# A change to a kernel

A Trainium2 kernel in Tile. Each change is traced through the code before it is run; then its result is given, and at the end why.

## The reference

~~~python
import jax, jax.numpy as jnp
from jax import lax
import numpy as np
D_MODEL = 2048
BATCH = 1
SEQ = 512
DEPTH = 1
CHUNK = 64
HEAD_DIM = 128
N_HEADS_SB = 8
N_HEADS_FOX = 8
W_SB = N_HEADS_SB * HEAD_DIM
W_FOX = N_HEADS_FOX * HEAD_DIM
MIX_WIDTH = W_SB + W_FOX
IN_COLS = 3 * W_SB + 3 * W_FOX + N_HEADS_FOX
D_FF = 4 * D_MODEL
Q_BLOCK = 128
EPS = 1e-6
kernel_name = "hybrid_stickbreaking_fox_block"
def rmsnorm(x, g):
    xf = x.astype(jnp.float32)
    var = jnp.mean(xf * xf, axis=-1, keepdims=True)
    return (xf * lax.rsqrt(var + EPS) * g.astype(jnp.float32)).astype(x.dtype)
def head_rmsnorm(o, g):
    of = o.astype(jnp.float32)
    of = of * lax.rsqrt(jnp.mean(of * of, axis=-1, keepdims=True) + EPS)
    b, h, s, d = o.shape
    of = jnp.transpose(of, (0, 2, 1, 3)).reshape(b, s, h * d)
    return (of * g.astype(jnp.float32)).astype(o.dtype)
def split_heads(t, n_heads):
    b, s, _ = t.shape
    return jnp.transpose(t.reshape(b, s, n_heads, HEAD_DIM), (0, 2, 1, 3))
def stick_breaking_attention(q, k, v):
    seq = q.shape[2]
    scale = HEAD_DIM ** -0.5
    outs = []
    for i in range(seq // Q_BLOCK):
        end = (i + 1) * Q_BLOCK
        qb = q[:, :, i * Q_BLOCK:end]
        kb = k[:, :, :end]
        vb = v[:, :, :end]
        z = jnp.einsum('bhqd,bhkd->bhqk', qb, kb).astype(jnp.float32) * scale
        t_pos = i * Q_BLOCK + jnp.arange(Q_BLOCK)
        s_pos = jnp.arange(end)
        causal = s_pos[None, :] < t_pos[:, None]
        log_beta = jax.nn.log_sigmoid(z)
        log_keep = jnp.where(causal, jax.nn.log_sigmoid(-z), 0.0)
        rest = lax.cumsum(log_keep, axis=3, reverse=True) - log_keep
        a = jnp.where(causal, jnp.exp(log_beta + rest), 0.0)
        outs.append(jnp.einsum('bhqk,bhkd->bhqd', a.astype(v.dtype), vb))
    return jnp.concatenate(outs, axis=2)
def forgetting_attention(q, k, v, log_f):
    seq = q.shape[2]
    scale = HEAD_DIM ** -0.5
    c = lax.cumsum(log_f.astype(jnp.float32), axis=2)
    outs = []
    for i in range(seq // Q_BLOCK):
        end = (i + 1) * Q_BLOCK
        qb = q[:, :, i * Q_BLOCK:end]
        kb = k[:, :, :end]
        vb = v[:, :, :end]
        z = jnp.einsum('bhqd,bhkd->bhqk', qb, kb).astype(jnp.float32) * scale
        z = z + c[:, :, i * Q_BLOCK:end, None] - c[:, :, None, :end]
        t_pos = i * Q_BLOCK + jnp.arange(Q_BLOCK)
        s_pos = jnp.arange(end)
        causal = s_pos[None, :] <= t_pos[:, None]
        p = jax.nn.softmax(jnp.where(causal, z, -jnp.inf), axis=-1)
        outs.append(jnp.einsum('bhqk,bhkd->bhqd', p.astype(v.dtype), vb))
    return jnp.concatenate(outs, axis=2)
def setup_inputs(seed: int = 0) -> dict:
    key = jax.random.key(seed)
    ks = jax.random.split(key, 12)
    f32 = jnp.float32
    x = jax.random.normal(ks[0], (BATCH, SEQ, D_MODEL), f32)
    g_attn = 1.0 + 0.05 * jax.random.normal(ks[1], (DEPTH, D_MODEL), f32)
    w_in = jax.random.normal(ks[2], (DEPTH, D_MODEL, IN_COLS), f32) * D_MODEL ** -0.5
    b_f = jax.random.uniform(ks[3], (DEPTH, N_HEADS_FOX), f32, 1.0, 4.0)
    g_out_sb = 1.0 + 0.05 * jax.random.normal(ks[4], (DEPTH, W_SB), f32)
    g_out_fox = 1.0 + 0.05 * jax.random.normal(ks[5], (DEPTH, W_FOX), f32)
    w_out = jax.random.normal(ks[6], (DEPTH, MIX_WIDTH, D_MODEL), f32) * MIX_WIDTH ** -0.5
    g_mlp = 1.0 + 0.05 * jax.random.normal(ks[7], (DEPTH, D_MODEL), f32)
    w_up = jax.random.normal(ks[8], (DEPTH, D_MODEL, D_FF), f32) * D_MODEL ** -0.5
    w_down = jax.random.normal(ks[9], (DEPTH, D_FF, D_MODEL), f32) * D_FF ** -0.5
    g_final = 1.0 + 0.05 * jax.random.normal(ks[10], (D_MODEL,), f32)
    return {"x": x, "g_attn": g_attn, "w_in": w_in, "b_f": b_f,
            "g_out_sb": g_out_sb, "g_out_fox": g_out_fox, "w_out": w_out,
            "g_mlp": g_mlp, "w_up": w_up, "w_down": w_down, "g_final": g_final}
def reference(x, g_attn, w_in, b_f, g_out_sb, g_out_fox, w_out, g_mlp, w_up, w_down, g_final):
    o0 = 3 * W_SB
    o1 = o0 + 3 * W_FOX
    for l in range(DEPTH):
        h = rmsnorm(x, g_attn[l])
        proj = jnp.einsum('bsd,de->bse', h, w_in[l])
        qa = split_heads(proj[..., 0:W_SB], N_HEADS_SB)
        ka = split_heads(proj[..., W_SB:2 * W_SB], N_HEADS_SB)
        va = split_heads(proj[..., 2 * W_SB:o0], N_HEADS_SB)
        qf = split_heads(proj[..., o0:o0 + W_FOX], N_HEADS_FOX)
        kf = split_heads(proj[..., o0 + W_FOX:o0 + 2 * W_FOX], N_HEADS_FOX)
        vf = split_heads(proj[..., o0 + 2 * W_FOX:o1], N_HEADS_FOX)
        f_logit = proj[..., o1:].astype(jnp.float32) + b_f[l].astype(jnp.float32)
        log_f = jnp.transpose(jax.nn.log_sigmoid(f_logit), (0, 2, 1))
        o_sb = stick_breaking_attention(qa, ka, va)
        o_fox = forgetting_attention(qf, kf, vf, log_f)
        mixed = jnp.concatenate([head_rmsnorm(o_sb, g_out_sb[l]),
                                 head_rmsnorm(o_fox, g_out_fox[l])], axis=-1)
        x = x + jnp.einsum('bse,ed->bsd', mixed, w_out[l])
        h2 = rmsnorm(x, g_mlp[l])
        u = jax.nn.relu(jnp.einsum('bsd,df->bsf', h2, w_up[l]))
        x = x + jnp.einsum('bsf,fd->bsd', u * u, w_down[l])
    return rmsnorm(x, g_final)
_drawn_inputs = setup_inputs
def setup_inputs(seed=0):
    import zlib
    import numpy as np
    out = dict(_drawn_inputs(seed))
    spreads = {}
    factors = {}
    for name, (base, spread) in spreads.items():
        noise = np.random.default_rng([zlib.crc32(name.encode()), seed]).standard_normal(out[name].shape)
        drawn = base * np.exp(spread * noise) if base else spread * noise
        out[name] = __import__('jax').numpy.asarray(drawn.astype(out[name].dtype))
    for name, factor in factors.items():
        out[name] = (out[name] * factor).astype(out[name].dtype)
    return out
~~~

## The kernel

This version passes the check below. Parts that the changes do not touch are left out, as marked.

~~~python
from contextlib import ExitStack
import concourse.bass as bass
import concourse.tile as tile
from concourse import mybir
from concourse._compat import with_exitstack
from concourse.masks import make_identity
F32 = mybir.dt.float32
F32R = mybir.dt.float32r
AF = mybir.ActivationFunctionType
ALU = mybir.AluOpType
PSUM = bass.MemoryType.PSUM
P = 128
NT = 512
TB = NT // P
D = 2048
KC = D // P
NH = 8
DFF = 4 * D
EPS = 1e-6
SCALE = P ** -0.5
NEG = -1.0e30
WSB = NH * P
O1 = 6 * WSB
NU = DFF // P // 2
OFF_Q = [896, 1024, 512, 0]
OFF_T = [0, 512, 1024, 896]
@with_exitstack
def block_kernel(ctx, tc, x, g_attn, w_in, b_f, g_out_sb, g_out_fox, w_out, g_mlp, w_up, w_down, g_final, y):
    nc = tc.nc
    pe, act, dve, pool, sp = nc.tensor, nc.scalar, nc.vector, nc.gpsimd, nc.sync
# ... lines 31 to 33 left out
    cp = ctx.enter_context(tc.tile_pool(name="const", bufs=1))
    wp = ctx.enter_context(tc.tile_pool(name="w", bufs=3))
    cp.tile([P, 96], F32, name="pad0")
    pad = ctx.enter_context(tc.tile_pool(name="pad", bufs=1, side="right"))
    pad.tile([P, 120], F32, name="pad2")
    up_cm = tc.tile_pool(name="u", bufs=1, side="right")
    up = up_cm.__enter__()
    dp = ctx.enter_context(tc.tile_pool(name="dp", bufs=1, space=bass.MemoryType.DRAM))
    acc_cm = tc.tile_pool(name="acc", bufs=4, space=PSUM)
    acc = acc_cm.__enter__()
    lows = [None]
    def split(hi, lo, src, scale=None):
        if scale is None:
            ins = act.copy(hi, src)
            lows[0] = dve.tensor_tensor(lo, src, hi.bitcast(F32), op=ALU.subtract)
        else:
            ins = act.mul(hi, src, scale)
            dve.scalar_tensor_tensor(lo, src, scale, hi.bitcast(F32), op0=ALU.mult, op1=ALU.subtract)
        return ins
    def hi_lo(n):
        return [wp.tile([P, 2 * NT], F32R, tag=f"w{c}", name=f"w{c}")[:, :n] for c in "hl"]
    def load_w(src, a, b):
        raw = wp.tile([P, a, b], F32, tag="wraw", name="wraw")
        src = src if isinstance(src, list) else [src]
        for i, r in enumerate(src):
            n = b // len(src)
            sp.dma_start(raw[:, :, i * n:(i + 1) * n], r)
        out = []
        per = min(a, 2 * NT // b)
        for i in range(0, a, per):
            hi, lo = (w.rearrange("p (a b) -> p a b", a=per) for w in hi_lo(per * b))
            split(hi, lo, raw[:, i:i + per, :])
            out += [(hi[:, j, :], lo[:, j, :]) for j in range(per)]
        return out
    def mm3(out, sh, sl, mh, ml, first, last):
        pe.matmul(out, sh, mh, start=first, stop=False, skip_group_check=True)
        pe.matmul(out, sh, ml, start=False, stop=False, skip_group_check=True)
        pe.matmul(out, sl, mh, start=False, stop=last, skip_group_check=True)
    def rsqrt(out, v, a, b):
        act.activation(a, v, AF.Ln)
        act.activation(a, a, AF.Exp, scale=-0.5)
        dve.scalar_tensor_tensor(b, a, -0.5, v, op0=ALU.mult, op1=ALU.mult)
        dve.tensor_tensor(b, b, a, op=ALU.mult)
        dve.scalar_tensor_tensor(out, b, 1.5, a, op0=ALU.add, op1=ALU.mult)
    def row_rstd(ss, name):
        v = cp.tile([P, TB], F32, name=name + "v")
        dve.tensor_reduce(v, ss, axis=mybir.AxisListType.X, op=ALU.add)
        dve.tensor_scalar(v, v, 1.0 / D, EPS, op0=ALU.mult, op1=ALU.add)
        a = cp.tile([P, TB], F32, name=name + "a")
        b = cp.tile([P, TB], F32, name=name + "b")
        rsqrt(v, v, a, b)
        return v
    def along_free(trp, r, wide):
        for t in range(TB):
            dve.tensor_copy(wide[:, t * P:(t + 1) * P], r[:, t:t + 1].to_broadcast([P, P]))
        ps = trp.tile([P, NT], F32, tag="tr", name="trb")
        for t in range(TB):
            pe.transpose(ps[:, t * P:(t + 1) * P], wide[:, t * P:(t + 1) * P], ident)
        return ps
    def u_tile(c):
        return tuple(up.tile([P, NT], F32R, tag=f"u{p}{c}", name=f"u{p}") for p in "hl")
    ident = cp.tile([P, P], F32, name="ident")
    make_identity(nc, ident)
    g_rows = cp.tile([KC, P], F32, name="g_rows")
    act.dma_start(g_rows, g_attn[0].rearrange("(h p) -> h p", p=P))
    act.preload_act_table_set("natural_log_exp_and_others")
    g_in = cp.tile([P, KC], F32, name="g_in")
    g_rest = cp.tile([P, KC + 2 * NH], F32, name="g_rest")
    g_up, g_sb, g_fx = g_rest[:, :KC], g_rest[:, KC:KC + NH], g_rest[:, KC + NH:]
    bf = cp.tile([P, NH], F32, name="bf")
    cp.tile([P, 16], F32, name="pad1")
    ss1 = cp.tile([P, TB, 4], F32, name="ss1")[:, :, :2]
    ss2 = cp.tile([P, TB, 4], F32, name="ss2")
    ss3 = cp.tile([P, TB, 4], F32, name="ss3")
    mixp_cm = tc.tile_pool(name="mix", bufs=1, side="right")
    mixp = mixp_cm.__enter__()
    mixed = mixp.tile([P, 2 * NH, NT], F32, name="mixed")
    with (
        tc.tile_pool(name="hp", bufs=1) as hp,
        tc.tile_pool(name="att", bufs=1, side="right") as at,
    ):
        utri = at.tile([P, P], F32R, name="utri")
        onesr = at.tile([P, P], F32R, name="onesr")
        hH = hp.tile([P, KC, NT], F32R, name="hH")
        hL = hp.tile([P, KC, NT], F32R, name="hL")
        xq = x.rearrange("(t p) c -> p t c", p=P)
        def transpose_x(k, trp):
            c, i = divmod(k, 4)
            ps = trp.tile([P, NT], F32, tag="tr", name="tr")
            for t in range(TB):
                pe.transpose(ps[:, t * P:(t + 1) * P], mixed[:, 4 * c + t, i * P:(i + 1) * P], ident)
            return split(hH[:, k, :], hL[:, k, :], ps, g_in[:, k:k + 1])
        def accumulate_v(c0, m, steps, prepare=None, more=None):
            per = NT // m
            banks = [acc.tile([P, NT], F32, tag="acc", name="accv") for _ in range(2 if more is not None else TB // per)]
            if more is not None:
                banks += [more.tile([P, NT], F32, tag="more", name="accm") for _ in range(2)]
# ... lines 131 to 144 left out
        def take_v(ps, pairs=1):
            vs = [tuple(at.tile([P, TB, 2 * P], F32R, tag=f"v{c}", name=f"v{c}", bufs=3) for c in "hl") for _ in range(pairs)]
            for t in range(TB):
                for i, (vh, vl) in enumerate(vs):
                    split(vh[:, t, :], vl[:, t, :], ps[t][:, i * 2 * P:(i + 1) * 2 * P], r1[:, t:t + 1])
            return vs
        def project_q(c0, c, rb):
            ps = acc.tile([P, NT], F32, tag="acc", name="accq")
# ... lines 153 to 158 left out
            f = at.tile([P, NT], F32, tag="uh4", name="qf")
# ... lines 160 to 163 left out
        def wide(name, dt=F32):
            return at.tile([P, 1280], dt, tag=name, name=name)
        def scores(q, k):
            s = atp.tile([P, 1536], F32, tag="s", name="s")
            for i in (3, 2, 0, 1):
                n = (i + 1) * P
                qs = slice(i * P, (i + 1) * P)
                mm3(s[:, OFF_Q[i]:OFF_Q[i] + n], q[0][:, qs], q[1][:, qs], k[0][:, :n], k[1][:, :n], i != 0, True)
            return s[:, :1280]
        def rows(w):
            return [w[:, OFF_Q[i]:OFF_Q[i] + (i + 1) * P] for i in range(TB)]
        def causal(w, op, fill):
            for d, n in ((w[:, P:1280].rearrange("p (a b) -> p a b", b=384)[:, :, 256:], 3), (w[:, 896:1024], 1)):
                pool.affine_select(out=d, in_=d, compare_op=op, fill=fill, base=0,
                                   pattern=[[0, n], [-1, P]] if n > 1 else [[-1, P]], channel_multiplier=1)
        def weigh(h, v, hc, w, gv, left=2):
            pt = atp.tile([P, 1536], F32, tag="s", name="pt")
# ... lines 181 to 187 left out
            if left == 0:
                oq = atp.tile([P, 1536], F32, tag="s", name="oq")
                o, q = oq[:, :NT], oq[:, NT:2 * NT]
            else:
                o, q = atp.tile([P, NT], F32, tag="o", name="o"), None
# ... lines 193 to 196 left out
            if left == 0:
                os_, ra = (at.tile([P, NT], F32, name=f"{c}_last") for c in ("os", "ra"))
            else:
                os_ = at.tile([P, NT], F32, tag="ul4", name="os")
                ra = at.tile([P, NT], F32, tag="uh5", name="ra")
            if left == 1:
                n1 = at.tile([P, 2 * NT], F32, tag="vh", name="n1", bufs=3)
                n2 = at.tile([P, 2 * NT], F32R, tag="vl", name="n2", bufs=3)
# ... lines 205 to 211 left out
            if q is None:
                q = atp.tile([P, NT], F32, tag="o", name="ssq")
# ... lines 214 to 232 left out
        def attend_fox(h, v, hc, q, k):
            ck = atp.tile([P, NT], F32, tag="o", name="ck")
            pe.matmul(ck, nsel[:, h, :], ckT, start=True, stop=True)
            cb = at.tile([P, NT], F32, tag="ul5", name="cb")
# ... lines 237 to 242 left out
            ml = at.tile([P, P], F32, tag="ml", name="ml")
# ... lines 244 to 255 left out
        def v_columns(h):
            return 2 * WSB + h * P if h < NH else o0 + 2 * WSB + (h - NH) * P
        with tc.tile_pool(name="tr0", bufs=2, space=PSUM) as trp:
            def columns(out, v, n):
                ps = trp.tile([P, NT], F32, tag="tr", name="trg")
                pe.transpose(ps[:, :n], v, ident[:n, :n])
                dve.tensor_copy(out, ps[:, :n])
            def column_vectors(out, *rows):
                n = sum(r.shape[0] for r in rows)
                v = at.tile([n, P], F32, tag="rows", name="rows")
                i = 0
                for r in rows:
                    act.dma_start(v[i:i + r.shape[0], :], r)
                    i += r.shape[0]
                columns(out, v, n)
            X_AT = {0: 1, 1: 1, 2: 2, 4: 2, 6: 2, 8: 4, 12: 4}
# ... lines 272 to 290 left out
            psr = along_free(trp, r1, at.tile([P, NT], F32, tag="uh4", name="rw"))
            rb = at.tile([P, NT], F32, name="rb")
            rbq = at.tile([P, NT], F32, name="rbq")
            act.copy(rb, psr)
            act.mul(rbq, psr, SCALE)
            s = at.tile([P, P], F32, tag="uh5", name="tri")
# ... lines 297 to 299 left out
            one = at.tile([P, P], F32, tag="ul5", name="one")
            pool.memset(one, 1.0)
            dve.tensor_copy(onesr, one)
            nsel = at.tile([2 * NH, NH, P], F32R, name="nsel")
# ... lines 304 to 309 left out
        with tc.tile_pool(name="attp", bufs=1, space=PSUM) as atp:
            fl = at.tile([P, TB, NH], F32, name="fl")
            chl = at.tile([P, TB, 2 * NH], F32, name="chl")
            cr = at.tile([P, TB, NH], F32R, name="cr")
            cq = at.tile([P, TB, NH], F32, name="cq")
            lf = at.tile([P, TB, 2 * NH], F32R, name="lf")
            fe = at.tile([P, TB, NH], F32, name="fe")
# ... lines 317 to 324 left out
            cps = atp.tile([P, TB, 2 * NH], F32, tag="o", name="cps")
# ... lines 326 to 334 left out
            cT = atp.tile([2 * NH, NT], F32, tag="o", name="cT")
            for t in range(TB):
                pe.transpose(cT[:, t * P:(t + 1) * P], chl[:, t, :], ident)
            ckT = at.tile([2 * NH, NT], F32R, name="ckT")
            act.copy(ckT, cT)
            for n in range(0, 2 * NH, 2):
                def project(i):
                    h = order[n + i]
                    e = (o0 if h >= NH else 0) + h % NH * P
                    return project_q(e, 2 * i, rbq), project_q(e + WSB, 2 * i + 1, rb)
                def attend(i, qk):
                    h = order[n + i]
                    with tc.high_priority():
                        (attend_fox if h >= NH else attend_sb)(h % NH, v, i, *qk)
# ... lines 349 to 357 left out
    form = ctx.enter_context(tc.tile_pool(name="form", bufs=1, reuse_waits="tile"))
    F = {p: tuple(form.tile([P, KC // 2, 2 * P], F32R, tag=f"f{c}{p}", name=f"f{c}{p}") for c in "hl") for p in range(1, 8)}
    xp_cm = tc.tile_pool(name="xp", bufs=1, reuse_waits="tile")
    xp = xp_cm.__enter__()
    trp_cm = tc.tile_pool(name="tr1", bufs=4, space=PSUM, reuse_waits="tile")
    trp = trp_cm.__enter__()
    xd = [dp.tile([P, TB, NT], F32, name=f"xd{n}") for n in range(4)]
    def a_form(p, c, out):
        a11, a21, a12, a22 = (c[:, :, i, j:j + 2 * P] for i in range(2) for j in (0, 2 * P))
        if p == 5:
            dve.tensor_tensor(a22, a21, a22, op=ALU.add)
        if p == 6:
            dve.tensor_tensor(a22, a22, a11, op=ALU.subtract)
        if p == 7:
            dve.tensor_tensor(a21, a11, a21, op=ALU.subtract)
        if p == 3:
            dve.tensor_tensor(a12, a12, a22, op=ALU.subtract)
        split(*out, {1: a11, 2: a12, 5: a22, 6: a22, 4: a22, 7: a21, 3: a12}[p])
    A_ORDER = (1, 4, 5, 6, 2, 7, 3)
    for n in range(4):
        ns = slice(n * NT, (n + 1) * NT)
        ps = [acc.tile([P, NT], F32, tag="acc", name="acco") for _ in range(TB)]
        x2 = xp.tile([P, TB, NT], F32, tag="x2", name="x2")
        for k0 in range(0, 2 * NH, 2):
# ... lines 382 to 389 left out
            for t in range(TB):
                ts = slice(t * P, (t + 1) * P)
                for i in range(2):
                    mm3(ps[t], ms[i][0][:, ts], ms[i][1][:, ts], *w[i], k0 + i == 0, k0 + i == 2 * NH - 1)
        for t in range(TB):
            dve.tensor_tensor(x2[:, t, :], x2[:, t, :], ps[t], op=ALU.add)
            junk = xp.tile([P, NT], F32, tag="junk", name="junk")
            act.activation(junk, x2[:, t, :], AF.Square, accum_out=ss2[:, t, n:n + 1])
        hr = xp.tile([P, 2, 2, NT], F32, tag="hr", name="hr")
        for i in range(4):
            tr = trp.tile([P, NT], F32, tag="tr", name="tr1")
            for t in range(TB):
                pe.transpose(tr[:, t * P:(t + 1) * P], x2[:, t, i * P:(i + 1) * P], ident)
            k = 4 * n + i
            act.mul(hr[:, i // 2, i % 2, :], tr, g_up[:, k:k + 1])
        sp.dma_start(xd[n], x2)
        for p in A_ORDER:
            a_form(p, hr, [f[:, 2 * n:2 * n + 2, :] for f in F[p]])
    mixp_cm.__exit__(None, None, None)
    up_cm.__exit__(None, None, None)
    xp_cm.__exit__(None, None, None)
    trp_cm.__exit__(None, None, None)
    acc_cm.__exit__(None, None, None)
    v2 = cp.tile([P, TB], F32, name="v2")
    dve.tensor_reduce(v2, ss2, axis=mybir.AxisListType.X, op=ALU.add)
    dve.tensor_scalar(v2, v2, 1.0 / D, EPS, op0=ALU.mult, op1=ALU.add)
    ev = cp.tile([P, TB], F32, name="ev")
    dve.scalar_tensor_tensor(ev, v2, EPS, v2, op0=ALU.mult, op1=ALU.mult)
    rw = ctx.enter_context(tc.tile_pool(name="rw", bufs=5, side="right", reuse_waits="tile"))
    sg_cm = tc.tile_pool(name="sg", bufs=2, reuse_waits="tile")
    sg = sg_cm.__enter__()
    ups_cm = tc.tile_pool(name="ups", bufs=1, space=PSUM, reuse_waits="tile")
    ups = ups_cm.__enter__()
    GROUPS = [(0, 2)] + [(u, 4) for u in range(2, NU - 2, 4)]
    ufd = {}
    for u0, n in GROUPS:
        t_ = {p: dp.tile([P, 2, n, 2 * P], F32, name=f"ufd{p}_{u0}") for p in range(1, 8)}
        for j in range(0, n, 2):
            ufd[u0 + j] = {p: t_[p][:, :, j:j + 2, :] for p in t_}
            ufd[u0, n] = t_
    usd = [dp.tile([P, 2, 2, NT], F32, name=f"usd{u}") for u in range(2)]
    class Unit:
        def __init__(self, u):
            self.u = u
            cols = slice(2 * u * P, 2 * (u + 1) * P)
            rows_ = w_up.rearrange("(a i p) f -> i p a f", i=2, p=P)
            if u == 0:
                self.b = [[wp.tile([P, KC // 2, P], F32, tag="wraw", name="wq") for _ in range(2)] for _ in range(1)]
                for j in range(2):
                    sp.dma_start(self.b[0][j], rows_[0][:, :, j * P:(j + 1) * P])
            else:
                self.b = []
            for i in range(len(self.b), 2):
                raw = rw.tile([P, KC // 2, 2 * P], F32, tag="rw", name="wu")
                sp.dma_start(raw, rows_[i][:, :, cols])
                self.b.append([raw[:, :, j * P:(j + 1) * P] for j in range(2)])
            self.A, self.B, self.C = (ups.tile([P, NT], F32, tag=c, name=f"ps{c}", bufs=n)[:, :2 * P]
                                      for c, n in (("a", 3), ("b", 2), ("c", 3)))
            if u % 2 == 0:
                hidden[0] = sg.tile([P, 2, 2, NT], F32, tag="c", name="c")
            self.pair = hidden[0]
            self.c = hidden[0][:, u % 2]
        def product(self, p):
            (b11, b12), (b21, b22) = self.b
            if p == 5:
                dve.tensor_tensor(b11, b12, b11, op=ALU.subtract)
            if p == 6:
                dve.tensor_tensor(b11, b22, b11, op=ALU.subtract)
            if p == 4:
                dve.tensor_tensor(b21, b21, b11, op=ALU.subtract)
            if p == 7:
                dve.tensor_tensor(b12, b22, b12, op=ALU.subtract)
            hi, lo = (w.rearrange("p (a b) -> p a b", b=P) for w in hi_lo(2 * NT))
            split(hi, lo, {1: b11, 2: b21, 5: b11, 6: b11, 4: b21, 7: b12, 3: b22}[p])
            ps = {1: self.A, 6: self.A, 7: self.A, 4: self.A, 2: self.B, 5: self.C, 3: self.C}[p]
            for a in range(KC // 2):
                mm3(ps, hi[:, a, :], lo[:, a, :], F[p][0][:, a, :], F[p][1][:, a, :], a == 0 and p in (1, 2, 5), a == KC // 2 - 1)
            t1, t2 = slice(0, 2 * P), slice(2 * P, NT)
            if p in (1, 6, 7):
                self.m = sg.tile([P, 2 * P], F32, tag=f"m{p}", name=f"s{p}")
                act.copy(self.m, self.A)
                if p == 6:
                    self.m6 = self.m
                if p == 1:
                    self.m1 = self.m
            if p == 7:
                dve.tensor_tensor(self.c[:, 1, t2], self.m, self.C, op=ALU.add)
            if p == 2:
                dve.tensor_tensor(self.c[:, 0, t1], self.m1, self.B, op=ALU.add)
            if p == 4:
                act.copy(self.c[:, 0, t2], self.A)
            if p == 3:
                dve.tensor_tensor(self.c[:, 1, t1], self.m6, self.C, op=ALU.add)
                act.activation(self.c, self.c, AF.Relu)
                act.activation(self.c, self.c, AF.Square)
    def store_form(p, c, dst):
        st = sg.tile([P, 2, 2, 2 * P], F32R, tag="st", name="st")
        a_form(p, c, (st[:, 0], st[:, 1]))
        sp.dma_start(dst, st.bitcast(F32))
    hidden = {}
    todo = []
    old = None
    for u in range(NU + 1):
        new = Unit(u) if u < NU else None
        for who, p in ((new, 1), (old, 4), (new, 5), (new, 6), (old, 3), (new, 2), (new, 7)):
            if who is None:
                continue
            who.product(p)
            if todo:
                store_form(*todo.pop(0))
            if p == 3 and who.u % 2 == 1 and who.u < NU - 2:
                todo += [(q, who.pair, ufd[who.u - 1][q]) for q in A_ORDER]
        old = new
    for u in range(2):
        for h in range(2):
            st = sg.tile([P, 2, NT], F32R, tag="st", name="su")
            split(st[:, 0], st[:, 1], hidden[0][:, u, h])
            sp.dma_start(usd[u][:, :, h, :], st.bitcast(F32))
    sg_cm.__exit__(None, None, None)
    ups_cm.__exit__(None, None, None)
    SUM_AT = {2: 1, 4: 5, 7: 6, 3: 2, 5: 7, 6: 4}
    UF_AT = {1: 1, 2: 5, 5: 6, 6: 2, 4: 7, 7: 4, 3: 3}
    ORDER = (1, 2, 5, 6, 4, 7, 3)
    QUADS = [[2, 3], [4, 7]]
    M = {p: form.tile([P, 2, 2, NT], F32, tag=f"fl{SUM_AT[p]}", name=f"m{p}") for p in SUM_AT}
    def x2(t, n):
        return M[QUADS[t // 2][n // 2]][:, t % 2, n % 2, :]
    sp_ = ctx.enter_context(tc.tile_pool(name="spare", bufs=1, reuse_waits="tile"))
    dps_cm = tc.tile_pool(name="dps", bufs=2, space=PSUM, reuse_waits="tile")
    dps = dps_cm.__enter__()
    mps_cm = tc.tile_pool(name="mps", bufs=1, space=PSUM, reuse_waits="tile")
    mps = mps_cm.__enter__()
    M1 = [mps.tile([P, 2, NT], F32, name=f"m1{db}") for db in range(2)]
    uf = {}
    def load_uf(p, group):
        uf[p] = form.tile([P, 2, group[1], 2 * P], F32R, tag=f"fh{UF_AT[p]}", name=f"uf{p}")
        sp.dma_start(uf[p].bitcast(F32), ufd[group][p])
    def load_b(group, db):
        u0, n = group
        rows_ = w_down[2 * u0 * P:2 * (u0 + n) * P].rearrange("(u s p) c -> s p u c", s=2, p=P)
        b = []
        for j in range(2):
            for s in range(2):
                t_ = rw.tile([P, n, NT], F32, tag="rw", name="wd")
                c0 = j * 2 * NT + db * NT
                sp.dma_start(t_, rows_[s][:, :, c0:c0 + NT])
                b.append(t_)
        return b
    def product(p, b, db, n, first):
        b11, b21, b12, b22 = b
        if p == 5:
            dve.tensor_tensor(b11, b12, b11, op=ALU.subtract)
        if p == 6:
            dve.tensor_tensor(b11, b22, b11, op=ALU.subtract)
        if p == 4:
            dve.tensor_tensor(b21, b21, b11, op=ALU.subtract)
        if p == 7:
            dve.tensor_tensor(b12, b22, b12, op=ALU.subtract)
        src = {1: b11, 2: b21, 5: b11, 6: b11, 4: b21, 7: b12, 3: b22}[p]
        ps = M1[db] if p == 1 else dps.tile([P, 2, NT], F32, tag="dps", name="accd")
        for u0 in range(0, n, 2):
            hi, lo = (w.rearrange("p (a b) -> p a b", a=2) for w in hi_lo(2 * NT))
            split(hi, lo, src[:, u0:u0 + 2, :])
            for t in range(2):
                ts = slice(t * P, (t + 1) * P)
                for u in range(2):
                    mm3(ps[:, t, :], uf[p][:, 0, u0 + u, ts], uf[p][:, 1, u0 + u, ts], hi[:, u, :], lo[:, u, :],
                        u0 + u == 0 and (first or p != 1), u0 + u == n - 1)
        if p == 1:
            return
        if first and p in (5, 6):
            act.copy(M[p][:, :, db, :], ps)
        else:
            dve.tensor_tensor(M[p][:, :, db, :], M[p][:, :, db, :], ps, op=ALU.add)
    for p in ORDER:
        load_uf(p, GROUPS[0])
    for p, t0, j in ((2, 0, 0), (4, 1, 0), (7, 1, 1), (3, 0, 1)):
        for db in range(2):
            sp.dma_start(M[p][:, :, db, :], xd[2 * j + db][:, 2 * t0:2 * t0 + 2, :])
        for t in range(2):
            act.mul(M[p][:, t], M[p][:, t], v2[:, 2 * t0 + t:2 * t0 + t + 1])
    dve.tensor_tensor(M[4], M[4], M[7], op=ALU.subtract)
    ws, us, late = {}, [None, None], []
    def last_weights(n, at_):
        raw = rw.tile([P, 4, NT], F32, tag="rw", name="wl")
        f = 2 * (NU - 2)
        sp.dma_start(raw, w_down[f * P:(f + 4) * P, n * NT:(n + 1) * NT].rearrange("(a p) c -> p a c", p=P))
        for u in range(2):
            t_ = at_[u]([P, 2, 2, NT], f"ws{n}_{u}")
            ws[n, u] = (t_[:, 0], t_[:, 1])
            split(t_[:, 0], t_[:, 1], raw[:, 2 * u:2 * u + 2, :])
    def in_form(p):
        return lambda shape, name: form.tile(shape, F32R, tag=f"fh{UF_AT[p]}", name=name)
    def in_spare(tag):
        return lambda shape, name: sp_.tile(shape, F32R, tag=tag, name=name)
    def last_hidden(u, at_):
        t_ = at_([P, 2, 2, NT], f"us{u}")
        sp.dma_start(t_.bitcast(F32), usd[u])
        us[u] = (t_[:, 0], t_[:, 1])
    for g, group in enumerate(GROUPS):
        for db in range(2):
            if g == len(GROUPS) - 1 and db == 1:
                last_hidden(0, in_spare("us0"))
                last_weights(0, [in_spare("ws0"), in_spare("ws1")])
            b = load_b(group, db)
            for p in ORDER:
                product(p, b, db, group[1], g == 0)
                if db == 1 and g < len(GROUPS) - 1:
                    load_uf(p, GROUPS[g + 1])
    last_low = lows[0]
    last_hidden(1, in_form(1))
    def closing(db, *sums):
        for o, a, b_ in sums:
            dve.tensor_tensor(*(M1[db] if i == 1 else M[i][:, :, db, :] for i in (o, a, b_)), op=ALU.add)
    def last_product(t, n, pool_, tag):
        ts = slice(t * P, (t + 1) * P)
        ps = pool_.tile([P, NT], F32, tag=tag, name="acce")
        for i in range(4):
            wh, wl = ws[n, i // 2]
            mm3(ps, *(h[:, i % 2, ts] for h in us[i // 2]), wh[:, i % 2, :], wl[:, i % 2, :], i == 0, i == 3)
        ins = dve.tensor_tensor(x2(t, n), x2(t, n), ps, op=ALU.add)
        junk = sp_.tile([P, NT], F32, tag="junk", name="junk3")
        act.activation(junk, x2(t, n), AF.Square, accum_out=ss3[:, t, n:n + 1])
        if (t, n) != (TB - 1, 3):
            pool.tensor_tensor(x2(t, n), x2(t, n), gf[:, n * NT:(n + 1) * NT], op=ALU.mult)
        return ins
    def last_row(t):
        v, a, b_ = (cp.tile([P, 1], F32, name=f"{c}3{t}") for c in "vab")
# ... lines 618 to 633 left out
        else:
# ... lines 635 to 637 left out
            dve.tensor_scalar(x2(t, 2), x2(t, 2), v, None, op0=ALU.mult)
            for n, q in ((0, sp), (3, act), (2, sp), (1, act)):
                q.dma_start(rows_[:, n * NT:(n + 1) * NT], x2(t, n))
    with tc.issue_after(last_low.ins):
        last_weights(1, [in_form(2), in_form(5)])
        for db in range(2):
            closing(db, (2, 2, 1), (6, 6, 1))
        for n in (2, 3):
            closing(n - 2, (3, 3, 6), (3, 3, 5))
            last_weights(n, [in_form(6), in_form(4)] if n == 2 else [in_form(7), in_form(3)])
    mps_cm.__exit__(None, None, None)
    dps_cm.__exit__(None, None, None)
    tps = ctx.enter_context(tc.tile_pool(name="tps", bufs=4, space=PSUM, reuse_waits="tile"))
    acc = ctx.enter_context(tc.tile_pool(name="acc2", bufs=4, space=PSUM, reuse_waits="tile"))
    gf = form.tile([P, D], F32, tag="fl3", name="gf")
# ... lines 653 to 657 left out
    for db in range(2):
# ... lines 659 to 666 left out
_INS = ["x", "g_attn", "w_in", "b_f", "g_out_sb", "g_out_fox", "w_out", "g_mlp", "w_up", "w_down", "g_final"]
_OUTS = [((1, 512, 2048), "float32")]
def kernel(**inputs):
# ... lines 670 to 676 left out
    for name in _INS:
        a = _np.ascontiguousarray(inputs[name])
        arrays[f"in_{name}_dram"] = a
        args.append(nc.dram_tensor(f"in_{name}_dram", a.shape, _mybir.dt.from_np(a.dtype), kind="ExternalInput").ap())
    for i, (shape, dtype) in enumerate(_OUTS):
        dt = _mybir.dt.from_np(_np.dtype(dtype))
        args.append(nc.dram_tensor(f"out_{i}_dram", shape, dt, kind="ExternalOutput").ap())
# ... lines 684 to 689 left out
~~~

## The check

Each version is built for the chip and then run in the instruction-level simulator with its race detector on. The run must end, and the outputs must be finite and agree with the reference within bounds. A version can fail by a data race, a semaphore race, a deadlock, NaN or inf, wrong values, a read of memory that it has not written, or a refusal by the build. The simulator fills memory that was never written with NaN and refuses most reads of bytes that still belong to an earlier tile. Tile gives a tile its slot at its first write; tiles of one tag take their slots in the order in which the code first writes them, while other ready work may be reordered; a deadlock over slots is found when the kernel is built.

## Change 1, to the kernel above

~~~diff
--- before.py
+++ after.py
@@ -50,7 +50,12 @@
             ins = act.mul(hi, src, scale)
             dve.scalar_tensor_tensor(lo, src, scale, hi.bitcast(F32), op0=ALU.mult, op1=ALU.subtract)
         return ins
+    more_parts, turn = [], [0]
     def hi_lo(n):
+        turn[0] += 1
+        i = turn[0] % (3 + len(more_parts))
+        if i >= 3:
+            return [w[:, :n] for w in more_parts[i - 3]()]
         return [wp.tile([P, 2 * NT], F32R, tag=f"w{c}", name=f"w{c}")[:, :n] for c in "hl"]
     def load_w(src, a, b):
         raw = wp.tile([P, a, b], F32, tag="wraw", name="wraw")
@@ -357,22 +362,24 @@
                     attend(i, qk[i])
     form = ctx.enter_context(tc.tile_pool(name="form", bufs=1, reuse_waits="tile"))
     F = {p: tuple(form.tile([P, KC // 2, 2 * P], F32R, tag=f"f{c}{p}", name=f"f{c}{p}") for c in "hl") for p in range(1, 8)}
+    sm = ctx.enter_context(tc.tile_pool(name="sm", bufs=2, reuse_waits="tile"))
     xp_cm = tc.tile_pool(name="xp", bufs=1, reuse_waits="tile")
     xp = xp_cm.__enter__()
     trp_cm = tc.tile_pool(name="tr1", bufs=4, space=PSUM, reuse_waits="tile")
     trp = trp_cm.__enter__()
     xd = [dp.tile([P, TB, NT], F32, name=f"xd{n}") for n in range(4)]
-    def a_form(p, c, out):
+    def a_form(p, c, out, s=None):
         a11, a21, a12, a22 = (c[:, :, i, j:j + 2 * P] for i in range(2) for j in (0, 2 * P))
+        s = a22 if s is None else s
         if p == 5:
-            dve.tensor_tensor(a22, a21, a22, op=ALU.add)
+            dve.tensor_tensor(s, a21, a22, op=ALU.add)
         if p == 6:
-            dve.tensor_tensor(a22, a22, a11, op=ALU.subtract)
+            dve.tensor_tensor(s, s, a11, op=ALU.subtract)
         if p == 7:
             dve.tensor_tensor(a21, a11, a21, op=ALU.subtract)
         if p == 3:
-            dve.tensor_tensor(a12, a12, a22, op=ALU.subtract)
-        split(*out, {1: a11, 2: a12, 5: a22, 6: a22, 4: a22, 7: a21, 3: a12}[p])
+            dve.tensor_tensor(a12, a12, s, op=ALU.subtract)
+        split(*out, {1: a11, 2: a12, 5: s, 6: s, 4: a22, 7: a21, 3: a12}[p])
     A_ORDER = (1, 4, 5, 6, 2, 7, 3)
     for n in range(4):
         ns = slice(n * NT, (n + 1) * NT)
@@ -393,8 +400,6 @@
                     mm3(ps[t], ms[i][0][:, ts], ms[i][1][:, ts], *w[i], k0 + i == 0, k0 + i == 2 * NH - 1)
         for t in range(TB):
             dve.tensor_tensor(x2[:, t, :], x2[:, t, :], ps[t], op=ALU.add)
-            junk = xp.tile([P, NT], F32, tag="junk", name="junk")
-            act.activation(junk, x2[:, t, :], AF.Square, accum_out=ss2[:, t, n:n + 1])
         hr = xp.tile([P, 2, 2, NT], F32, tag="hr", name="hr")
         for i in range(4):
             tr = trp.tile([P, NT], F32, tag="tr", name="tr1")
@@ -403,30 +408,30 @@
             k = 4 * n + i
             act.mul(hr[:, i // 2, i % 2, :], tr, g_up[:, k:k + 1])
         sp.dma_start(xd[n], x2)
-        for p in A_ORDER:
-            a_form(p, hr, [f[:, 2 * n:2 * n + 2, :] for f in F[p]])
+        s12 = xp.tile([P, 2, 2 * P], F32, tag="s12", name="s12")
+        for p in (1, 5, 6, 2, 7, 4, 3):
+            if n == 3 and p == 4:
+                break
+            a_form(p, hr, [f[:, 2 * n:2 * n + 2, :] for f in F[p]], s12)
+        for t in range(TB):
+            junk = xp.tile([P, NT], F32, tag="junk", name="junk")
+            act.activation(junk, x2[:, t, :], AF.Square, accum_out=ss2[:, t, n:n + 1])
     mixp_cm.__exit__(None, None, None)
     up_cm.__exit__(None, None, None)
-    xp_cm.__exit__(None, None, None)
     trp_cm.__exit__(None, None, None)
     acc_cm.__exit__(None, None, None)
-    v2 = cp.tile([P, TB], F32, name="v2")
-    dve.tensor_reduce(v2, ss2, axis=mybir.AxisListType.X, op=ALU.add)
-    dve.tensor_scalar(v2, v2, 1.0 / D, EPS, op0=ALU.mult, op1=ALU.add)
-    ev = cp.tile([P, TB], F32, name="ev")
-    dve.scalar_tensor_tensor(ev, v2, EPS, v2, op0=ALU.mult, op1=ALU.mult)
     rw = ctx.enter_context(tc.tile_pool(name="rw", bufs=5, side="right", reuse_waits="tile"))
-    sg_cm = tc.tile_pool(name="sg", bufs=2, reuse_waits="tile")
-    sg = sg_cm.__enter__()
-    ups_cm = tc.tile_pool(name="ups", bufs=1, space=PSUM, reuse_waits="tile")
+    ups_cm = tc.tile_pool(name="ups", bufs=2, space=PSUM, reuse_waits="tile")
     ups = ups_cm.__enter__()
-    GROUPS = [(0, 2)] + [(u, 4) for u in range(2, NU - 2, 4)]
-    ufd = {}
+    mps_cm = tc.tile_pool(name="mps", bufs=1, space=PSUM, side="right", reuse_waits="tile")
+    mps = mps_cm.__enter__()
+    M1 = [mps.tile([P, 2, NT], F32, name="m1_0")]
+    GROUPS = [(0, 3), (3, 3)] + [(u, 4) for u in range(6, NU - 2, 4)]
+    ufd, at_unit = {}, {}
     for u0, n in GROUPS:
-        t_ = {p: dp.tile([P, 2, n, 2 * P], F32, name=f"ufd{p}_{u0}") for p in range(1, 8)}
-        for j in range(0, n, 2):
-            ufd[u0 + j] = {p: t_[p][:, :, j:j + 2, :] for p in t_}
-            ufd[u0, n] = t_
+        ufd[u0, n] = {p: dp.tile([P, 2, n, 2 * P], F32, name=f"ufd{p}_{u0}") for p in range(1, 8)}
+        for j in range(n):
+            at_unit[u0 + j] = (u0, n), j
     usd = [dp.tile([P, 2, 2, NT], F32, name=f"usd{u}") for u in range(2)]
     class Unit:
         def __init__(self, u):
@@ -443,13 +448,13 @@
                 raw = rw.tile([P, KC // 2, 2 * P], F32, tag="rw", name="wu")
                 sp.dma_start(raw, rows_[i][:, :, cols])
                 self.b.append([raw[:, :, j * P:(j + 1) * P] for j in range(2)])
-            self.A, self.B, self.C = (ups.tile([P, NT], F32, tag=c, name=f"ps{c}", bufs=n)[:, :2 * P]
-                                      for c, n in (("a", 3), ("b", 2), ("c", 3)))
-            if u % 2 == 0:
-                hidden[0] = sg.tile([P, 2, 2, NT], F32, tag="c", name="c")
-            self.pair = hidden[0]
-            self.c = hidden[0][:, u % 2]
+            self.A, self.B, self.C = (ups.tile([P, NT], F32, tag=c, name=f"ps{c}")[:, :2 * P] for c in "abc")
         def product(self, p):
+            if p == 2:
+                if self.u % 2 == 0:
+                    hidden[0] = sg[0].tile([P, 2, 2, NT], F32, tag="c", name="c", bufs=2)
+                self.pair = hidden[0]
+                self.c = hidden[0][:, self.u % 2]
             (b11, b12), (b21, b22) = self.b
             if p == 5:
                 dve.tensor_tensor(b11, b12, b11, op=ALU.subtract)
@@ -466,7 +471,7 @@
                 mm3(ps, hi[:, a, :], lo[:, a, :], F[p][0][:, a, :], F[p][1][:, a, :], a == 0 and p in (1, 2, 5), a == KC // 2 - 1)
             t1, t2 = slice(0, 2 * P), slice(2 * P, NT)
             if p in (1, 6, 7):
-                self.m = sg.tile([P, 2 * P], F32, tag=f"m{p}", name=f"s{p}")
+                self.m = sm.tile([P, 2 * P], F32, tag="m6" if p == 6 else "m", name=f"s{p}", bufs=2 if p == 6 else 1)
                 act.copy(self.m, self.A)
                 if p == 6:
                     self.m6 = self.m
@@ -482,45 +487,26 @@
                 dve.tensor_tensor(self.c[:, 1, t1], self.m6, self.C, op=ALU.add)
                 act.activation(self.c, self.c, AF.Relu)
                 act.activation(self.c, self.c, AF.Square)
-    def store_form(p, c, dst):
-        st = sg.tile([P, 2, 2, 2 * P], F32R, tag="st", name="st")
+    def store_form(p, c, u):
+        st = wp.tile([P, 2, 2, 2 * P], F32R, tag="wraw", name="st")
         a_form(p, c, (st[:, 0], st[:, 1]))
-        sp.dma_start(dst, st.bitcast(F32))
-    hidden = {}
-    todo = []
-    old = None
-    for u in range(NU + 1):
-        new = Unit(u) if u < NU else None
-        for who, p in ((new, 1), (old, 4), (new, 5), (new, 6), (old, 3), (new, 2), (new, 7)):
-            if who is None:
-                continue
-            who.product(p)
-            if todo:
-                store_form(*todo.pop(0))
-            if p == 3 and who.u % 2 == 1 and who.u < NU - 2:
-                todo += [(q, who.pair, ufd[who.u - 1][q]) for q in A_ORDER]
-        old = new
-    for u in range(2):
-        for h in range(2):
-            st = sg.tile([P, 2, NT], F32R, tag="st", name="su")
-            split(st[:, 0], st[:, 1], hidden[0][:, u, h])
-            sp.dma_start(usd[u][:, :, h, :], st.bitcast(F32))
-    sg_cm.__exit__(None, None, None)
-    ups_cm.__exit__(None, None, None)
-    SUM_AT = {2: 1, 4: 5, 7: 6, 3: 2, 5: 7, 6: 4}
-    UF_AT = {1: 1, 2: 5, 5: 6, 6: 2, 4: 7, 7: 4, 3: 3}
-    ORDER = (1, 2, 5, 6, 4, 7, 3)
+        (g0, j0), (g1, j1) = (at_unit[u + i] for i in range(2))
+        if g0 == g1:
+            sp.dma_start(ufd[g0][p][:, :, j0:j0 + 2, :], st.bitcast(F32))
+        else:
+            for i, (g, j) in enumerate(((g0, j0), (g1, j1))):
+                sp.dma_start(ufd[g][p][:, :, j, :], st[:, :, i, :].bitcast(F32))
+    def store_last(u, h):
+        st = wp.tile([P, 2, NT], F32R, tag="wraw", name="su")
+        split(st[:, 0], st[:, 1], hidden[0][:, u, h])
+        sp.dma_start(usd[u][:, :, h, :], st.bitcast(F32))
+    ORDER = (1, 5, 2, 6, 3, 7, 4)
+    UF_AT = dict(zip(ORDER, (1, 5, 6, 2, 7, 4, 3)))
+    SUM_AT = dict(zip(ORDER[1:], (1, 5, 6, 2, 7, 4)))
     QUADS = [[2, 3], [4, 7]]
-    M = {p: form.tile([P, 2, 2, NT], F32, tag=f"fl{SUM_AT[p]}", name=f"m{p}") for p in SUM_AT}
+    M, uf = {}, {}
     def x2(t, n):
         return M[QUADS[t // 2][n // 2]][:, t % 2, n % 2, :]
-    sp_ = ctx.enter_context(tc.tile_pool(name="spare", bufs=1, reuse_waits="tile"))
-    dps_cm = tc.tile_pool(name="dps", bufs=2, space=PSUM, reuse_waits="tile")
-    dps = dps_cm.__enter__()
-    mps_cm = tc.tile_pool(name="mps", bufs=1, space=PSUM, reuse_waits="tile")
-    mps = mps_cm.__enter__()
-    M1 = [mps.tile([P, 2, NT], F32, name=f"m1{db}") for db in range(2)]
-    uf = {}
     def load_uf(p, group):
         uf[p] = form.tile([P, 2, group[1], 2 * P], F32R, tag=f"fh{UF_AT[p]}", name=f"uf{p}")
         sp.dma_start(uf[p].bitcast(F32), ufd[group][p])
@@ -528,15 +514,15 @@
         u0, n = group
         rows_ = w_down[2 * u0 * P:2 * (u0 + n) * P].rearrange("(u s p) c -> s p u c", s=2, p=P)
         b = []
-        for j in range(2):
-            for s in range(2):
+        for s in range(2):
+            for j in range(2):
                 t_ = rw.tile([P, n, NT], F32, tag="rw", name="wd")
                 c0 = j * 2 * NT + db * NT
                 sp.dma_start(t_, rows_[s][:, :, c0:c0 + NT])
                 b.append(t_)
         return b
-    def product(p, b, db, n, first):
-        b11, b21, b12, b22 = b
+    def second(p, b, db, n, first):
+        b11, b12, b21, b22 = b
         if p == 5:
             dve.tensor_tensor(b11, b12, b11, op=ALU.subtract)
         if p == 6:
@@ -548,28 +534,74 @@
         src = {1: b11, 2: b21, 5: b11, 6: b11, 4: b21, 7: b12, 3: b22}[p]
         ps = M1[db] if p == 1 else dps.tile([P, 2, NT], F32, tag="dps", name="accd")
         for u0 in range(0, n, 2):
-            hi, lo = (w.rearrange("p (a b) -> p a b", a=2) for w in hi_lo(2 * NT))
-            split(hi, lo, src[:, u0:u0 + 2, :])
+            m = min(2, n - u0)
+            hi, lo = (w.rearrange("p (a b) -> p a b", a=m) for w in hi_lo(m * NT))
+            split(hi, lo, src[:, u0:u0 + m, :])
             for t in range(2):
                 ts = slice(t * P, (t + 1) * P)
-                for u in range(2):
+                for u in range(m):
                     mm3(ps[:, t, :], uf[p][:, 0, u0 + u, ts], uf[p][:, 1, u0 + u, ts], hi[:, u, :], lo[:, u, :],
                         u0 + u == 0 and (first or p != 1), u0 + u == n - 1)
         if p == 1:
             return
-        if first and p in (5, 6):
+        if first:
+            if p not in M:
+                M[p] = form.tile([P, 2, 2, NT], F32, tag=f"fl{SUM_AT[p]}", name=f"m{p}")
             act.copy(M[p][:, :, db, :], ps)
         else:
             dve.tensor_tensor(M[p][:, :, db, :], M[p][:, :, db, :], ps, op=ALU.add)
-    for p in ORDER:
-        load_uf(p, GROUPS[0])
-    for p, t0, j in ((2, 0, 0), (4, 1, 0), (7, 1, 1), (3, 0, 1)):
-        for db in range(2):
-            sp.dma_start(M[p][:, :, db, :], xd[2 * j + db][:, 2 * t0:2 * t0 + 2, :])
+    def add_residual(p, db):
+        t0, j = {2: (0, 0), 3: (0, 1), 4: (1, 0), 7: (1, 1)}[p]
+        r = wp.tile([P, 2, NT], F32, tag="wraw", name="xr")
+        sp.dma_start(r, xd[2 * j + db][:, 2 * t0:2 * t0 + 2, :])
         for t in range(2):
-            act.mul(M[p][:, t], M[p][:, t], v2[:, 2 * t0 + t:2 * t0 + t + 1])
-    dve.tensor_tensor(M[4], M[4], M[7], op=ALU.subtract)
-    ws, us, late = {}, [None, None], []
+            act.mul(r[:, t], r[:, t], v2[:, 2 * t0 + t:2 * t0 + t + 1])
+        dve.tensor_tensor(M[p][:, :, db, :], M[p][:, :, db, :], r, op=ALU.add)
+        if p == 7:
+            dve.tensor_tensor(M[4][:, :, db, :], M[4][:, :, db, :], r, op=ALU.subtract)
+    v2 = cp.tile([P, TB], F32, name="v2")
+    dve.tensor_reduce(v2, ss2, axis=mybir.AxisListType.X, op=ALU.add)
+    dve.tensor_scalar(v2, v2, 1.0 / D, EPS, op0=ALU.mult, op1=ALU.add)
+    ev = cp.tile([P, TB], F32, name="ev")
+    dve.scalar_tensor_tensor(ev, v2, EPS, v2, op0=ALU.mult, op1=ALU.mult)
+    def parts_at(pool_, tag):
+        t_ = pool_.tile([P, 2, 2 * NT], F32R, tag=tag, name="wx")
+        return [t_[:, 0], t_[:, 1]]
+    hidden = {}
+    todo, sg = [], []
+    old = None
+    for u in range(NU + 1):
+        new = Unit(u) if u < NU else None
+        if u == NU - 1:
+            for p in ORDER:
+                load_uf(p, GROUPS[0])
+            b_first = load_b(GROUPS[0], 0)
+        if new is None:
+            second(1, b_first, 0, GROUPS[0][1], True)
+        for i, (who, p) in enumerate(((new, 1), (old, 4), (new, 5), (new, 6), (old, 3), (new, 2), (new, 7))):
+            if who is None:
+                continue
+            who.product(p)
+            if u == 0 and p == 6:
+                for q in (4, 3):
+                    a_form(q, hr, [f[:, 6:, :] for f in F[q]], s12)
+                xp_cm.__exit__(None, None, None)
+                hx = ctx.enter_context(tc.tile_pool(name="hx", bufs=1, reuse_waits="tile"))
+                more_parts.append(lambda: parts_at(hx, "hx"))
+                sg_cm = tc.tile_pool(name="sg", bufs=1, reuse_waits="tile")
+                sg.append(sg_cm.__enter__())
+            if todo and i in (0, 2, 4, 5):
+                store_form(*todo.pop(0))
+            if p == 3 and who.u % 2 == 1 and who.u < NU - 2:
+                todo += [(q, who.pair, who.u - 1) for q in A_ORDER]
+        old = new
+    ups_cm.__exit__(None, None, None)
+    mps2_cm = tc.tile_pool(name="mps2", bufs=1, space=PSUM, side="right", reuse_waits="tile")
+    M1.append(mps2_cm.__enter__().tile([P, 2, NT], F32, name="m1_1"))
+    dps_cm = tc.tile_pool(name="dps", bufs=2, space=PSUM, reuse_waits="tile")
+    dps = dps_cm.__enter__()
+    more_parts.append(lambda: parts_at(form, "fl3"))
+    ws, us = {}, [None, None]
     def last_weights(n, at_):
         raw = rw.tile([P, 4, NT], F32, tag="rw", name="wl")
         f = 2 * (NU - 2)
@@ -580,24 +612,38 @@
             split(t_[:, 0], t_[:, 1], raw[:, 2 * u:2 * u + 2, :])
     def in_form(p):
         return lambda shape, name: form.tile(shape, F32R, tag=f"fh{UF_AT[p]}", name=name)
-    def in_spare(tag):
-        return lambda shape, name: sp_.tile(shape, F32R, tag=tag, name=name)
-    def last_hidden(u, at_):
-        t_ = at_([P, 2, 2, NT], f"us{u}")
-        sp.dma_start(t_.bitcast(F32), usd[u])
-        us[u] = (t_[:, 0], t_[:, 1])
+    def last_hidden(u, *tiles):
+        us[u] = []
+        for i in range(2):
+            t_ = tiles[i]([P, 2, NT], f"us{u}_{i}")
+            sp.dma_start(t_.bitcast(F32), usd[u][:, :, i, :])
+            us[u].append((t_[:, 0], t_[:, 1]))
+    jobs = [lambda a=a: store_form(*a) for a in todo] + [lambda u=u, h=h: store_last(u, h) for u in range(2) for h in range(2)]
+    pieces = [(p, db) for db in range(2) for p in (2, 3, 7, 4)]
+    spare = None
     for g, group in enumerate(GROUPS):
+        last = g == len(GROUPS) - 1
         for db in range(2):
-            if g == len(GROUPS) - 1 and db == 1:
-                last_hidden(0, in_spare("us0"))
-                last_weights(0, [in_spare("ws0"), in_spare("ws1")])
-            b = load_b(group, db)
-            for p in ORDER:
-                product(p, b, db, group[1], g == 0)
-                if db == 1 and g < len(GROUPS) - 1:
+            if last and db == 1:
+                in_w = lambda shape, name: wp.tile(shape, F32R, tag="wraw", name=name)
+                last_hidden(0, in_w, in_w)
+                last_weights(0, [lambda shape, name, i=i: spare.tile(shape, F32R, name=name) for i in range(2)])
+            b = b_first if g + db == 0 else load_b(group, db)
+            for i, p in enumerate(ORDER):
+                if g + db + i:
+                    second(p, b, db, group[1], g == 0)
+                if db == 1 and not last:
                     load_uf(p, GROUPS[g + 1])
+                if g == 1 and jobs and i % 2 == 0:
+                    jobs.pop(0)()
+                if g > 1 and pieces and i == 2:
+                    add_residual(*pieces.pop(0))
+        if g == 1:
+            sg_cm.__exit__(None, None, None)
+            spare = ctx.enter_context(tc.tile_pool(name="spare", bufs=1, reuse_waits="tile"))
     last_low = lows[0]
-    last_hidden(1, in_form(1))
+    both = form.tile([P, 2, 2, NT], F32R, tag=f"fh{UF_AT[1]}", name="us1")
+    last_hidden(1, *(lambda shape, name, i=i: both[:, i] for i in range(2)))
     def closing(db, *sums):
         for o, a, b_ in sums:
             dve.tensor_tensor(*(M1[db] if i == 1 else M[i][:, :, db, :] for i in (o, a, b_)), op=ALU.add)
@@ -606,9 +652,9 @@
         ps = pool_.tile([P, NT], F32, tag=tag, name="acce")
         for i in range(4):
             wh, wl = ws[n, i // 2]
-            mm3(ps, *(h[:, i % 2, ts] for h in us[i // 2]), wh[:, i % 2, :], wl[:, i % 2, :], i == 0, i == 3)
+            mm3(ps, *(h[:, ts] for h in us[i // 2][i % 2]), wh[:, i % 2, :], wl[:, i % 2, :], i == 0, i == 3)
         ins = dve.tensor_tensor(x2(t, n), x2(t, n), ps, op=ALU.add)
-        junk = sp_.tile([P, NT], F32, tag="junk", name="junk3")
+        junk = spare.tile([P, NT], F32, tag="junk", name="junk3")
         act.activation(junk, x2(t, n), AF.Square, accum_out=ss3[:, t, n:n + 1])
         if (t, n) != (TB - 1, 3):
             pool.tensor_tensor(x2(t, n), x2(t, n), gf[:, n * NT:(n + 1) * NT], op=ALU.mult)
@@ -639,14 +685,15 @@
             for n, q in ((0, sp), (3, act), (2, sp), (1, act)):
                 q.dma_start(rows_[:, n * NT:(n + 1) * NT], x2(t, n))
     with tc.issue_after(last_low.ins):
-        last_weights(1, [in_form(2), in_form(5)])
+        last_weights(1, [in_form(5), in_form(2)])
         for db in range(2):
             closing(db, (2, 2, 1), (6, 6, 1))
         for n in (2, 3):
             closing(n - 2, (3, 3, 6), (3, 3, 5))
-            last_weights(n, [in_form(6), in_form(4)] if n == 2 else [in_form(7), in_form(3)])
+            last_weights(n, [in_form(6), in_form(3)] if n == 2 else [in_form(7), in_form(4)])
+    dps_cm.__exit__(None, None, None)
+    mps2_cm.__exit__(None, None, None)
     mps_cm.__exit__(None, None, None)
-    dps_cm.__exit__(None, None, None)
     tps = ctx.enter_context(tc.tile_pool(name="tps", bufs=4, space=PSUM, reuse_waits="tile"))
     acc = ctx.enter_context(tc.tile_pool(name="acc2", bufs=4, space=PSUM, reuse_waits="tile"))
     gf = form.tile([P, D], F32, tag="fl3", name="gf")
~~~

### Trace

1. Hunks in order.
   - `hi_lo` rotates over `wh`/`wl` and `more_parts`.
   - Pool `sm` is added, and `a_form` gains a scratch `s`.
   - `junk` moves later, `s12` is added, and forms 4 and 3 of n=3 are deferred.
   - `xp` stays open longer, `ups` gets bufs=2, and `M1[0]` sits in right-side PSUM.
   - Groups become (0,3),(3,3),(6,4)…, with `at_unit`.
   - `Unit` claims `c` at p==2, and `m` tags move to `sm`.
   - `store_form`/`store_last` use `wraw`.
   - New `ORDER`, `UF_AT` and `SUM_AT`; `load_b` order changes; `second` handles odd n; `M` is created lazily; `add_residual` is new.
   - `uf` and `b_first` are prefetched at u=31; `hx`, `sg`, `spare`, `jobs` and the tail tags change.

2. `a_form` with `s12`. Order 1,5,6,2,7,4,3 gives s=a21+a22, then s-a11; a12 is split; a21 becomes a11-a21; a22 is untouched; a12 becomes a12-s. For n=3 the loop breaks at p=4, so `F[4][6:]` and `F[3][6:]` are missing until u=0. There `for q in (4, 3)` fills them after product 6. First reads are `(old,4)` and `(old,3)` at u=1. `hr` and `s12` still hold n=3 because `xp` exits after that. In `store_form`, s is a22 and `A_ORDER` splits 4 before 5, so the old values hold.

3. PSUM. `ups` has three tags times 2 = 6 banks and `M1[0]` takes 2, so 8. After `ups` exits: M1[0] 2, M1[1] 2, `dps` 2×2 = 4, again 8. Does tag `a` survive with two slots? Unit u ends at `(old,4)` in trip u+1, while unit u+1 starts there; unit u+2 comes later. C ends at `(old,3)`, also inside trip u+1. Starts occur only for p in 1,2,5, each in its own bank. `M1[db]` starts only at g=0, u0+u=0. The Trainium skill says one `first_mm` clears its whole bank; each t half of M1 is a bank of its own, so no other group is cleared.

4. `sm`. `m` (one slot): p=1 writes, p=2 reads `m1`, p=7 writes and reads at once. `m6` (two slots): written in trip u, read at `(old,3)` in u+1 after unit u+1 wrote the other slot. The order closes.

5. SBUF while `mixed` is live, in bytes; `up` and the `wraw` size rest partly on lines left out, taking 8 u tiles and 4096. wp 36864, form 114688, sm 3072, xp 8192+2048+8192+2048=20480, mixed 32768, up 16384, const with pads about 2912: 227168. 224 KiB is 229376, before any DMA scratch is taken off. The old `sg` phase needed 36864+114688+30720+40960+2912=226144, so the full 16 KiB scratch cannot be reserved here. Fit is likely, but not proven exactly. The `sg` phase now: 36864+114688+3072+8192+16384+40960+2912=223072. The `spare` phase is 2048 more, 225120. Both are below the old peak.

6. Pool stacks. Left: form, sm, xp; xp exits on top (`rw` is right), then hx, sg; sg exits on top, then spare. PSUM right: mps, mps2, exited in reverse. No mis-nesting is found.

7. Stores. NU=32, so groups cover 0..29. Pair (2,3): `at_unit` gives ((0,3),2) and ((3,3),0), so two DMAs of [P,2,256]. Pair (4,5) writes 1:3 of the second group. Four stores a trip serve seven per two trips. Pair (28,29) is queued at u=30, i=4: one at i=5, four at u=31, one at u=32 (only i=4 qualifies), leaving one. `jobs` is 1+4=5; g=1 offers 8 places, so all run before `sg` closes. The last pair's form 3 belongs to group (26,4), loaded at g=6. Does pair (30,31) overwrite anything? Pair (26,27) finishes at u=30, i=2, before first write at i=5.

8. Prefetch at u=31: `load_uf` for all p stands in code before unit 31 reads F in the same tags. Does `uf` take F's bytes early, or lock? The release of F waits on every accessor, including later ones, so the DMA waits. `uf[1]` needs F[1] free: product (31,1). `uf[7]` sits at fh4, needing product (31,4) in trip 32; `uf[4]` sits at fh3, needing (31,3). `second(1, …)` reads only `uf[1]` and b11, and stands before (31,4) in the order of tag `wh`. b11 can use the fifth `rw` slot (units 30 and 31 hold four). Would `sp` in code order lock, with `uf[7]` ahead of `b_first` and b11 needed before (31,4)? Yes, if taken in code order; but different tags and ready work may be reordered, and the scheduler passes unready DMAs, so `b_first` goes ahead. No cycle exists in the dependencies themselves.

9. F release order 1,5,6,2,7,4,3 equals `UF_AT`'s values; `SUM_AT` uses fl1,5,6,2,7,4, leaving fl3 for `parts_at(form, "fl3")`, then `gf`. F[3]'s low half is last read at u=32, before that lambda is added.

10. `second`. b is b11,b12,b21,b22, matching s outer, j inner. Order 1,5,2,6,3,7,4: b21 is read by 2 before 4 alters it; b11 is b12-b11, then b22-b12+b11, as before; b22 is never altered. n=3 runs m=2, then m=1, with stop at index 2. Each M is copied at first for both db halves, so no unwritten half is added to.

11. `add_residual`: eight pieces, twelve places from g=2. M[4] receives r4 and loses r7, the old M[4]-M[7]. `v2` is computed before, from a complete `ss2`. All compute operands are SBUF.

12. `hi_lo`: turn%4==3 takes `hx` [P,2,1024], 8 KiB, F32R; one slot, used in code order. Later turn%5==4 takes fl3. Slices stay contiguous for the rearranges.

13. Tail. `us[0]` holds two of three `wraw` slots to the end; the residual pieces ended at g=5, so none competes. ws1 takes fh5, fh6; ws2 takes fh2, fh7; ws3 takes fh4, fh3; us1 takes fh1: all distinct. `h[:, ts]` matches the new (hi, lo) list. The spare names ws0_0, ws0_1 and junk are distinct. The closing sums of 7 and 4 are left out, but depend on the same linear M values.

14. Weighing. No certain fault was found. The riskiest new access is the `uf` prefetch ahead of F's last reads, closed by releases that depend on all accessors and by reordering of unready DMAs; next is the space margin of step 5. The forecast is a pass, with a slot deadlock or a space refusal as the lesser possibilities.

Verdict before the run: it passes the check (chance of passing: 76 in 100).

### Result

The version passed the check. It also gave the right result on a Trainium2 chip.

## Why change 1 passed

A near version produced NaN or inf:

~~~text
NonfiniteError: ufd3_26_6634 has 131072 nan elements, 50%
~~~

From that version to this one:

~~~diff
--- before.py
+++ after.py
@@ -619,5 +619,5 @@
             sp.dma_start(t_.bitcast(F32), usd[u][:, :, i, :])
             us[u].append((t_[:, 0], t_[:, 1]))
-    jobs = [lambda u=u, h=h: store_last(u, h) for u in range(2) for h in range(2)]
+    jobs = [lambda a=a: store_form(*a) for a in todo] + [lambda u=u, h=h: store_last(u, h) for u in range(2) for h in range(2)]
     pieces = [(p, db) for db in range(2) for p in (2, 3, 7, 4)]
     spare = None
~~~

The easiest break is the tail of the stores. The guard `if todo and i in (0, 2, 4, 5)` allows four stores in a full trip, but the pair of units 28 and 29 is queued at u=30, after that trip's `i == 4` check. It then gets one store at i=5 and four at u=31. At u=32 `who` is None for the `new` entries, so only i=4 serves. That makes six of the seven forms; the last in `A_ORDER`, 3, stays in `todo`.

The added `[lambda a=a: store_form(*a) for a in todo]` writes it during g == 1. `load_uf` reads that group only at g=6, and `sg`, which holds the pair, closes after g=1.

The near version lacks that job. Its message names `ufd3_26`, form 3 of group (26, 4), with 131072 NaN elements, 50%. The tile has 128·2·4·256 = 262144 elements, and units 28 and 29 fill half of them. The rule comes from the check: unwritten memory is NaN. Code and message agree on the missing store.

The trace in hindsight. The forecast was right. Step 7 decided it: it counted one, four and one stores, "leaving one", and placed that store among the five `jobs`, before `load_uf` at g=6. The near version's message confirms that count. Step 5 rested partly on left-out lines (the u tiles, the `wraw` size, the constants). Step 8 relied on the scheduler passing unready DMAs, which the check states only in general; step 13 said of the closing sums that lines are left out. The pass settles the space doubt and the possible slot deadlock at u=31. The run on a chip gave the right result too.

To carry over. When deferred work is drained at fixed places in a loop, count the places left after the last item is queued, including a final trip that skips entries, and check that the remainder is written before its reader.
